# A change to a kernel

A Trainium2 kernel in raw Bass. Each change is traced through the code before it is run; then its result is given, and at the end why.

## The inputs

From the reference program:

~~~python
D_MODEL = 1024
BATCH = 1
SEQ = 512
DEPTH = 1
CHUNK = 64
Q_BLOCK = 128
POOL_WIDTH = D_MODEL // 2
POOL_WINDOWS = (2, 4, 8, 16)
N_POOL_GROUPS = len(POOL_WINDOWS)
POOL_GROUP = POOL_WIDTH // N_POOL_GROUPS
SB_HEAD_DIM = 64
SB_HEADS = (D_MODEL // 2) // SB_HEAD_DIM
SB_WIDTH = SB_HEADS * SB_HEAD_DIM
IN_WIDTH = POOL_WIDTH + 3 * SB_WIDTH
N_BRANCHES = 2
D_FF = 4 * D_MODEL
RMS_EPS = 1e-6
DEPTH_2 = 2
N_META = 16
N_A_LAYERS = DEPTH_2 // 2
N_B_LAYERS = DEPTH_2 - N_A_LAYERS
NORM_EPS = 1e-6
GDN_QK_HEADS = 8
GDN_V_HEADS = 16
GDN_DK = 128
GDN_DV = 128
GDN_CONV = 4
GDN_CHUNK = 64
GDN_QK_W = GDN_QK_HEADS * GDN_DK
GDN_V_W = GDN_V_HEADS * GDN_DV
GDN_CONV_W = 2 * GDN_QK_W + GDN_V_W
GDN_IN_W = GDN_CONV_W + GDN_V_W + 2 * GDN_V_HEADS
MLA_HEADS = 16
MLA_NOPE = 128
MLA_ROPE = 64
MLA_V = 128
MLA_Q_RANK = 256
MLA_KV_RANK = 128
MLA_QK = MLA_NOPE + MLA_ROPE
MLA_V_W = MLA_HEADS * MLA_V
MLA_IN_W = MLA_Q_RANK + MLA_V_W
ROPE_THETA = 10000.0
def setup_inputs(seed=0):
    out = dict(first_inputs(seed))
    for name, value in second_inputs(seed + 1).items():
        if name != "x":
            out[name + "_2"] = value
    return out
def setup_inputs(seed=0):
    import zlib
    import numpy as np
    out = dict(_drawn_inputs(seed))
    spreads = {}
    factors = {'pool_scale': 3.732,
     'b_gate': 8.0,
     'g_post_mix': 3.021,
     'g_pre_mlp': 3.278,
     'g_post_mlp': 3.426,
     'pre_norm_2': 2.696,
     'post_norm_2': 3.822,
     'gdn_out_norm_2': 5.064,
     'kv_norm_2': 5.725,
     'kv_latent_norm_2': 5.904,
     'mla_q_latent_norm_2': 8.0}
    for name, (base, spread) in spreads.items():
        noise = np.random.default_rng([zlib.crc32(name.encode()), seed]).standard_normal(out[name].shape)
        drawn = base * np.exp(spread * noise) if base else spread * noise
        out[name] = __import__('jax').numpy.asarray(drawn.astype(out[name].dtype))
    for name, factor in factors.items():
        out[name] = (out[name] * factor).astype(out[name].dtype)
    return out
~~~

## The kernel

This version passes the check below. Parts that the changes do not touch are left out, as marked.

~~~python
import concourse.bass as bass
import numpy as np
from concourse import mybir
from contextlib import ExitStack
F32 = mybir.dt.float32
FR = mybir.dt.float32r
BF16 = mybir.dt.bfloat16
ALU = mybir.AluOpType
ACT = mybir.ActivationFunctionType
AX = mybir.AxisListType
P = 128
D = 1024
KT = D // P
SEQ, META = 512, 16
T = META + SEQ
# ... lines 16 to 19 left out
NG = 4
HG = 4
UNITS = tuple((2 * p + a, i) for p in range(2) for a, i in
              ((0, 0), (1, 2), (0, 1), (1, 3), (1, 0), (0, 2), (1, 1), (0, 3)))
CHUNKS = 5
LATER = CHUNKS - 1
# ... lines 26 to 57 left out
HALVES = (slice(0, P // 2), slice(P // 2, P))
# ... lines 59 to 65 left out
def tokens(c):
    return (0, META) if c == 0 else (META + P * (c - 1), P)
def two(ap):
    return ap.rearrange("p (a b) -> p a b", a=2)
def build(nc, A, out):
    ctx = ExitStack()
    with ctx:
        def sb(name, cols, dt=F32):
            return ctx.enter_context(nc.sbuf_tensor(name, [P, cols], dt))
        raw = sb("raw", RING * PW)[:].rearrange("p (s n) -> p s n", s=RING)
        wsp = sb("wsp", RING * 2 * PW, FR)[:].rearrange("p (s h n) -> p s h n", s=RING, h=2)
        with nc.sbuf_tensor("y_late", [P, KT * T], FR) as late:
            YX = late[:].rearrange("p (h k t) -> p h k t", h=2, k=4)
# ... lines 79 to 84 stand in the diff
        def level_mask(l, n):
            at = mats[0:n, META_LEVELS, BLK * l:BLK * (l + 1)] if n == META else \
                mats[:, LANE_LEVELS + l - LANE_LEVEL, :]
            return at.unsqueeze(1).to_broadcast([n, HG, n])
# ... lines 89 to 95 stand in the diff
        qs_f = sb("qs_f", 1024)
        with nc.sbuf_tensor("wba_s", [P, 2 * 256 + 96], FR) as wba_all:
            pass
        wba_f = sb("wba_f", 2 * 256 + 96)
        wba_s = wba_all[:, 0:512].rearrange("p (h k n) -> p h k n", h=2, k=KT)
        ones_r = sb("ones_r", 2 * P, FR)[:].rearrange("p (m n) -> p m n", m=2)
        mats_b = sb("mats_b", 3 * P, BF16)[:].rearrange("p (m n) -> p m n", m=3)
        HS = sb("h_split", 2 * KT * T, FR)[:].rearrange("p (h k t) -> p h k t", h=2, k=KT)
        sm_all = sb("sm", 6 * CHUNKS * (16 + HG))
        sm = sm_all[:, 0:6 * CHUNKS * 16].rearrange("p (a c n) -> p a c n", a=6, c=CHUNKS)
        smg = sm_all[:, 6 * CHUNKS * 16:].rearrange("p (a c n) -> p a c n", a=6, c=CHUNKS)
        gate_rs = sm_all[:, 0:SEQ]
        cwg = sb("cwg", 32)
        negb = sb("negb", 16)
        tiny = sb("tiny", 16)
        F = sb("work", 9408)
        with nc.sbuf_tensor("y_split", [P, 2 * KT * T], FR) as yt:
            Y = yt[:].rearrange("p (h k t) -> p h k t", h=2, k=KT)
        OV = sb("ov", 2 * KT * T)
        with nc.sbuf_tensor("aux", [P, 3200], FR) as AUX:
            pass
        AX2 = sb("aux_f", 3200)
# ... lines 118 to 120 left out
        PS = ctx.enter_context(nc.psum_tensor("ps", [P, 8, 512], F32))
# ... lines 122 to 134 left out
        aprob = F[:, 2048 + 8 * SEQ:2048 + 8 * SEQ + 1280]
# ... lines 136 to 138 left out
        gate_home += [qs_f[:, 0:SEQ], qs_f[:, SEQ:2 * SEQ], F[:, 7424:7936], AX2[:, 2560:3072]]
        gate_home += [gates[:, m - 4, :] for m in range(8, 16)]
        TRI_OFF = [0, 512, 896, 1152]
        sph = AUX[:, 0:1280]
        spl = AUX[:, 1280:2560]
        PADC = 16
        pa, pb, pc = (F[:, 4096 + i * (PADC + SEQ):4096 + (i + 1) * (PADC + SEQ)] for i in range(3))
        pool_r = (F[:, 5680:5680 + SEQ], F[:, 8704:8704 + SEQ])
        POOL_BANKS = (0, 1, 2, 4)
        pool_c = tuple((AUX[:, i:i + 512], AUX[:, i + 512:i + 1024]) for i in (0, 1024))
# ... lines 149 to 152 left out
        br_a = (AX2[:, 0:512], AX2[:, 512:1024])
        br_b = (AX2[:, 1024:1536], AX2[:, 1536:2048])
        accT = F[:, 0:KT * T].rearrange("p (k t) -> p k t", k=KT)
        QKV = F[:, KT * T:2 * KT * T].rearrange("p (k t) -> p k t", k=KT)
        cv = (AX2[:, 0:3 + T], AX2[:, 532:532 + 3 + T])
# ... lines 158 to 163 stand in the diff
        TN = [quad(OV, 2560 + 512 * c) for c in range(CHUNKS)]
        AT = [quad(OV, 5120 + 512 * c) for c in range(CHUNKS)]
        U = [quad(AX2, 512 * c) for c in range(CHUNKS)]
        S = quad(OV, 7680)
        CL = (quad(F, 8448), quad(AX2, 2560))
# ... lines 169 to 175 left out
        def spread(t, c):
            return t.rearrange("p (c h j) -> p c h j", c=LATER, h=HG)[:, c - 1, :, :].unsqueeze(2)\
                .to_broadcast([P, HG, P // BLK, BLK])
        def by_block(ap):
            return ap.rearrange("p h (b j) -> p h b j", j=BLK)
        def block_mask(m):
            return mats[:, m, :].rearrange("p (b j) -> p b j", j=BLK).unsqueeze(1)\
                .to_broadcast([P, HG, P // BLK, BLK])
        VB, KD, R, VN, QD, SQO, RO = (quad(OV, 512 * i) for i in range(7))
        SD = quad(OV, 4112)
        zrow = (small[:, 0:T], wba_f[:, 0:T], F[:, 8448:8448 + T], AX2[:, 2560:2560 + T])
# ... lines 187 to 212 left out
        def sem(name):
            if name not in sems:
                sems[name] = ctx.enter_context(nc.semaphore(name))
            return sems[name]
# ... lines 217 to 220 left out
        def mat(i, n=P):
            return mats[0:n, i, 0:n]
# ... lines 223 to 226 left out
        def split_high(act, p, i=None, length=0):
# ... lines 228 to 232 left out
            act.activation(wsp[:, s, 0, :], raw[:, s, :], ACT.Copy).then_inc(hi_ready, 1)
        def split_low(pool, p, i=None, length=0):
            s = p % RING
            pool.wait_ge(hi_ready, turn(p + 1, i, length))
            pool.tensor_tensor(wsp[:, s, 1, :], raw[:, s, :], wsp[:, s, 0, :].bitcast(F32),
                               ALU.subtract).then_inc(lo_ready, 1)
# ... lines 239 to 316 left out
        def norm_rsqrt(act, tag, N, wide, b=4):
# ... lines 318 to 323 left out
            act.activation(dst, src, ACT.Ln, bias=col("eps")).then_inc(sem("norm_ln"), 1)
            act.wait_ge(sem("norm_ln"), nth(tag, 1, 1))
            act.activation(N["rs"], N["rs"], ACT.Exp, scale=-0.5).then_inc(sem("norm_rs"), 1)
# ... lines 327 to 340 left out
        def norm_high(act, tag, N, at):
            for kt in range(KT):
                act.wait_ge(sem("norm_scaled"), nth(tag, kt + 1, among=SPLITS))
                act.activation(at(0, kt), N["tmp"][kt % 2], ACT.Copy).then_inc(sem("norm_hi"), 1)
# ... lines 345 to 357 left out
        def gained_high(act, tag, kt, dst, src, gain, ready=None):
            if ready is not None:
                act.wait_ge(*ready)
            act.activation(dst, src, ACT.Copy, scale=col(gain, kt)).then_inc(sem("norm_hi"), 1)
        def gained_low(dve, tag, kt, dst, src, gain, hi):
            dve.wait_ge(sem("norm_hi"), nth(tag, kt + 1, among=SPLITS))
            dve.scalar_tensor_tensor(out=dst, in0=src, scalar=col(gain, kt), in1=hi.bitcast(F32),
                                     op0=ALU.mult, op1=ALU.subtract).then_inc(sem("norm_lo"), 1)
# ... lines 366 to 396 left out
        def sigmoid(act, count, buf, out_ap):
            act.wait_ge(sem("sig_min"), count)
            act.activation(buf, buf, ACT.Ln, bias=1.0).then_inc(sem("sig_ln"), 1)
            act.wait_ge(sem("sig_ln"), count)
            act.activation(out_ap, buf, ACT.Exp, scale=-1.0).then_inc(sem("sigmoid"), 1)
# ... lines 402 to 408 left out
        def gst(i, n, k):
            return i * n + k
        block = ctx.enter_context(nc.Block())
        @block.sync
        def _(sp):
            for q in range(4):
                sp.dma_start(X[:, 2 * q:2 * q + 2, META:T], A["x"][:, 2 * q:2 * q + 2, :]).then_inc(sem(f"x_in{q}"), 16)
            sp.dma_start(cols[:, :], A["cols"]).then_inc(sem("consts_in"), 16)
            sp.dma_start(mats[:, 0:NEG_TRIL_16, :], A["mats"][:, 0:NEG_TRIL_16, :]).then_inc(sem("consts_in"), 16)
            for p in range(RING):
                sp.dma_start(raw[:, p, :], A["w"][p]).then_inc(landed[p], 16)
            sp.dma_start(wp_raw, A["w_pool"]).then_inc(sem("small_in"), 16)
            sp.dma_start(wba_raw, A["w_ba"]).then_inc(sem("small_in"), 16)
# ... lines 422 to 428 stand in the diff
                sp.wait_ge(lo_ready, turn(p + 1, i, length))
                src = A["w"][p + RING] if i is None else \
                    A["w"][bass.ds(i * length + (p + RING), 1)].rearrange("a p n -> p (a n)")
                sp.dma_start(raw[:, p % RING, :], src).then_inc(landed[p % RING], 16)
            with sp.Fori(0, P_GDN // RING) as i:
                for s in range(RING):
                    refill(s, i, RING)
            def gdn_group(g, first):
                def weights(j):
                    refill(turn(*gdn_panel(j, g)))
                def m_out(c):
                    sp.wait_ge(sem("g_m1"), gst(g, CHUNKS, ORDER.index(c) + 1))
                    if not first:
# ... lines 442 to 448 stand in the diff
                weights(6)
                m_out(3)
                m_out(4)
                sp.wait_ge(sem("lanes_moved"), gst(g, ROWS_IN, M_OUT))
                if not first:
                    sp.wait_ge(sem("g_t16"), gst(g, LATER, 0))
# ... lines 455 to 460 stand in the diff
                sp.wait_ge(sem("lanes_moved"), gst(g, ROWS_IN, W_OUT))
                for a, dst in enumerate((row_w, row_wt)):
                    sp.dma_start(dst.rearrange("p (a j) -> p a j", j=BLK),
                                 w_home[a].rearrange("(a b) (i j) -> (b i) a j", b=P // BLK, i=BLK))\
                      .then_inc(sem("lanes_moved"), 16)
                for j in range(8, 12 if first else 16):
                    weights(j)
            gdn_groups(gdn_group)
            rest = STREAM - RING - (P_KV - RING)
            with sp.Fori(0, rest // RING) as i:
# ... lines 471 to 474 left out
            for k in range(KT):
                sp.wait_ge(*added("nD", k))
                sp.dma_start(out[:, k, :], X[:, k, META:T]).then_inc(sem("stored"), 16)
            sp.wait_ge(sem("stored"), 16 * KT)
        @block.gpsimd
        def _(pool):
# ... lines 481 to 486 left out
            pool.memset(F[:, 0:KT * SEQ], 0.0).then_inc(sem("acc_zero"), 1)
# ... lines 488 to 492 left out
            def gdn_group(g, first):
# ... lines 494 to 497 left out
                def eliminate(k):
# ... lines 499 to 506 left out
                    pool.tensor_tensor(below, below, tmp, ALU.subtract).then_inc(sem("g_lane"), 1)
# ... lines 508 to 510 left out
                if not first:
                    pool.wait_ge(sem("g_u16"), gst(g, LATER, 0))
# ... lines 513 to 527 left out
                for s, (l, c) in enumerate(STEPS):
                    n = tokens(c)[1]
                    if s == 0:
                        pool.wait_ge(sem("g_m1"), gst(g, CHUNKS, LATER))
# ... lines 532 to 567 left out
        def _(act):
# ... lines 569 to 571 left out
            act.activation(ones_r[:, 0, :], mats[:, NEG_TRI, :], ACT.Copy).then_inc(sem("const_act"), 1)
            act.activation(ones_r[:, 1, :], mats[:, NEG_ONES, :], ACT.Copy).then_inc(sem("const_act"), 1)
            act.activation(mats_b[:, 0, :], mats[:, IDENT, :], ACT.Copy).then_inc(sem("const_act"), 1)
            act.activation(mats_b[:, 1, :], mats[:, MASK_SB, :], ACT.Copy).then_inc(sem("const_act"), 1)
# ... lines 576 to 587 left out
            def pool_front(g):
# ... lines 589 to 591 left out
                act.activation(pa[:, PADC:], PS[:, POOL_BANKS[g], :], ACT.Copy).then_inc(sem("proj_ev"), 1)
# ... lines 593 to 596 left out
                act.activation(pool_c[g % 2][0], pool_r[g % 2], ACT.Copy).then_inc(sem("pool_hi"), 1)
            def pool_back(g):
                act.wait_ge(sem("pool_scaled"), g + 1)
                act.activation(Y[:, 0, g, REAL], pool_r[g % 2], ACT.Copy).then_inc(sem("pool_y"), 1)
# ... lines 601 to 605 left out
            def pair(i, first=False):
# ... lines 607 to 614 left out
                for j in range(2):
# ... lines 616 to 619 left out
                    for k in range(5):
                        if k < 4:
# ... lines 622 to 625 left out
                            act.activation(ab, PS[:, 7 - k, P * (3 - k):SEQ], ACT.Abs).then_inc(sem("att_abs"), 1)
                        if k:
                            c8, _, ab = step(k - 1)
                            act.wait_ge(sem("att_e"), c8)
                            act.activation(ab, ab, ACT.Ln, bias=1.0).then_inc(sem("att_ln"), 1)
                        if k < 4:
                            c8, _, ab = step(k)
                            act.wait_ge(sem("att_abs"), c8)
                            act.activation(ab, ab, ACT.Exp, scale=-1.0).then_inc(sem("att_e"), 1)
# ... lines 635 to 639 left out
                    for k in range(4):
                        st = 3 - k
                        act.wait_ge(sem("att_tri"), gst(i, 8, 4 * j + k + 1))
                        act.activation(aprob[:, TRI_OFF[st]:TRI_OFF[st] + SEQ - P * st],
                                       PS[:, 4 + st, P * st:SEQ], ACT.Exp).then_inc(sem("att_p"), 1)
# ... lines 645 to 653 left out
                act.activation(Y[:, 0, 4 + i, REAL], PS[:, 3, :], ACT.Copy).then_inc(sem("o_hi"), 1)
# ... lines 655 to 669 left out
            with act.Fori(0, 2) as i:
                for j in range(4):
                    split_high(act, P_BR + AHEAD + j, i, 4)
                    act.wait_ge(sem("br_sum"), gst(i, 4, j + 1))
                    act.activation(HS[:, 0, bass.ds(4 * i + j, 1), REAL].rearrange("p a t -> p (a t)"),
                                   br_a[j % 2], ACT.Copy).then_inc(sem("br_hi"), 1)
# ... lines 676 to 702 left out
                        square_ff(m - 1)
            with act.Fori(0, 3) as r:
                ff_round(r)
# ... lines 706 to 712 stand in the diff
            act.wait_ge(sem("ba_pe"), 1)
            act.activation(two(ba_f[0:32, :]), PS[0:32, 6:8, 0:HALF], ACT.Copy).then_inc(sem("ba_act"), 1)
            act.wait_ge(sem("ba_pe"), 2)
            act.activation(ba_e[:, 0, :, :], PS[:, 6, 0:160].rearrange("p (c n) -> p c n", c=CHUNKS)[:, :, 0:16],
                           ACT.Exp, scale=-1.0).then_inc(sem("ba_act"), 1)
            act.activation(al_e, rows_ab[:, 0:16], ACT.Exp).then_inc(sem("ba_act"), 1)
            act.wait_ge(sem("ba_dve"), 1)
            act.activation(ba_e[:, 2, :, :], ba_e[:, 1, :, :], ACT.Abs).then_inc(sem("ba_act"), 1)
            act.wait_ge(sem("ba_act"), 4)
            act.activation(ba_e[:, 2, :, :], ba_e[:, 2, :, :], ACT.Exp, scale=-1.0).then_inc(sem("ba_act"), 1)
            act.wait_ge(sem("ba_act"), 5)
            act.activation(ba_e[:, 2, :, :], ba_e[:, 2, :, :], ACT.Ln, bias=1.0).then_inc(sem("ba_act"), 1)
            act.wait_ge(sem("ba_pe"), 3)
            gcp = PS[:, 6, 0:160].rearrange("p (c a n) -> p c a n", c=CHUNKS, a=2)
            act.activation(sm[:, 2, :, :], gcp[:, :, 0, :], ACT.Copy).then_inc(sem("ba_act"), 1)
            act.activation(sm[:, 5, :, :], gcp[:, :, 1, :], ACT.Exp).then_inc(sem("ba_act"), 1)
            act.wait_ge(sem("ba_act"), 8)
# ... lines 730 to 735 stand in the diff
            def gdn_group(g, first):
                def split_ahead(j):
                    p, i, length = gdn_panel(j, g)
                    split_high(act, p + AHEAD, i, length)
                def bank(b, w, parts=P):
                    return PS[0:parts, b, :].rearrange("p (h n) -> p h n", h=HG)[:, :, 0:w]
                def conv_exp(t):
# ... lines 743 to 745 left out
                    act.activation(ee[t % 2], cv[t % 2][:, 0:T], ACT.Exp, scale=-1.0).then_inc(sem("sig_exp"), 1)
# ... lines 747 to 753 left out
                def l2_rsqrt(t):
# ... lines 755 to 758 left out
                    act.activation(two(l2r[t % 2]), acc2(6), ACT.Ln, bias=col("eps")).then_inc(sem("l2_ln"), 1)
                    act.wait_ge(sem("l2_ln"), c)
                    act.activation(l2r[t % 2], l2r[t % 2], ACT.Exp, scale=-0.5).then_inc(sem("l2_rs"), 1)
                def decays(c):
# ... lines 763 to 772 stand in the diff
                    act.wait_ge(sem("g_u0ps"), gst(g, 1, 1))
                    act.wait_ge(sem("g_act"), gst(g, 8, 8))
                    act.activation(U[0][0:META, :, 0:META], bank(4, META, META), ACT.Copy).then_inc(sem("g_u0"), 1)
                split_ahead(0)
# ... lines 777 to 814 left out
                for s, (l, c) in enumerate(STEPS):
# ... lines 816 to 823 left out
                    act.activation(QS[s % 2][0:rows, :, start:n],
                                   PS[0:rows, s % 2, :].rearrange("p (h n) -> p h n", h=HG)[:, :, start:n],
                                   ACT.Copy).then_inc(sem("g_qs"), 1)
# ... lines 827 to 830 left out
                def norm_o(c):
# ... lines 832 to 836 left out
                    act.activation(RO[:, :, 0:n], bank(2, n), ACT.Ln, bias=col("eps")).then_inc(sem("g_oln"), 1)
                    act.wait_ge(sem("g_oln"), at)
                    act.activation(RO[:, :, 0:n], RO[:, :, 0:n], ACT.Exp, scale=-0.5)\
                       .then_inc(sem("g_ro"), 1)
                def exp_z(t):
# ... lines 842 to 844 left out
                    act.activation(zsig, zrow[t], ACT.Exp, scale=-1.0).then_inc(sem("sig_exp"), 1)
                def sigmoid_z(t):
                    sigmoid(act, nth_z(g, t), zsig, zsig)
                def high_y(t):
                    act.wait_ge(sem("z_y0"), gst(g, 4, t + 1))
                    act.wait_ge(sem("z_y"), gst(g, 4, t + 1))
                    act.activation(YX[:, 0, t, :], zrow[t], ACT.Copy).then_inc(sem("z_hi"), 1)
                for c in range(CHUNKS):
                    n = tokens(c)[1]
                    at = gst(g, CHUNKS, c + 1)
                    if c:
# ... lines 856 to 862 stand in the diff
                        act.wait_ge(sem("g_o"), at - 1)
                    act.activation(VN[0:n, :, :], PS[0:n, 3, :].rearrange("p (h n) -> p h n", h=HG),
                                   ACT.Copy).then_inc(sem("g_vns"), 1)
# ... lines 866 to 870 left out
                    act.activation(SQO[:, :, 0:n], bank(4, n), ACT.Square).then_inc(sem("g_sqo"), 1)
# ... lines 872 to 882 left out
            def square_out(k):
                norm_square(act, "nC", lambda m: accT[:, m, :], NK, k, lambda m: (sem("g_add"), 8 * NG + m + 1))
# ... lines 885 to 887 left out
                square_out(k)
                if k % 2:
                    split_high(act, P_KV + k // 2)
# ... lines 891 to 896 stand in the diff
            split_high(act, P_KV + 3)
            for k in range(KT):
                gained_high(act, "n4", k, Y[:, 0, k, :], X[:, k, :], "kv_norm", ready=added("nC", k))
# ... lines 900 to 908 left out
            act.activation(two(rt[0]), acc2(0), ACT.Ln, bias=col("eps")).then_inc(sem("lat_act"), 1)
            act.wait_ge(sem("lat_act"), 2)
            act.activation(rt[0], rt[0], ACT.Exp, scale=-0.5).then_inc(sem("lat_act"), 1)
# ... lines 912 to 914 left out
            act.activation(ckv[:, 0, :], rt[1], ACT.Copy).then_inc(sem("lat_act"), 1)
            act.activation(gate_rs, NK["rs"][:, META:T], ACT.Copy).then_inc(sem("lat_act"), 1)
# ... lines 917 to 920 left out
            act.activation(qrs, PS[:, 3, :], ACT.Ln, bias=col("eps")).then_inc(sem("lat_act"), 1)
            act.wait_ge(sem("lat_act"), 8)
            act.activation(qrs, qrs, ACT.Exp, scale=-0.5).then_inc(sem("lat_act"), 1)
            for t in range(2):
                act.wait_ge(sem("lat_dve"), 10 + 2 * t)
                act.activation(cq[:, 0, t, :], qlat[t], ACT.Copy).then_inc(sem("lat_act"), 1)
            SCALE = float(192 ** -0.5)
            def mla_group(g, first):
# ... lines 929 to 933 left out
                def exp_z(t):
# ... lines 935 to 937 left out
                    act.activation(mzsig, mz[t], ACT.Exp, scale=-1.0).then_inc(sem("sig_exp"), 1)
                split_ahead(0)
                act.wait_ge(sem("m_kn"), gst(g, 1, 1))
                for h in range(HG):
                    act.activation(two(KN[:, h, :]), acc2(2 * h), ACT.Copy).then_inc(sem("kn_ev"), 1)
                split_ahead(1)
                act.wait_ge(sem("z_y"), gst(g, 4, 16))
                if not first:
                    for t in range(4):
                        act.activation(YM[:, 0, t, :], mz[t], ACT.Copy).then_inc(sem("z_hi"), 1)
# ... lines 948 to 989 left out
            for t in range(4):
                act.activation(YM[:, 0, t, :], mz[t], ACT.Copy).then_inc(sem("z_hi"), 1)
            for t in range(4):
                split_high(act, PANELS - 4 + AHEAD + t)
            norm_squares(act, "nD", lambda k: accT[:, k, REAL], N2r, ready=lambda k: (sem("m_add"), 8 * (NG + 1)))
            norm_rsqrt(act, "nD", N2r, False)
        @block.vector
        def _(dve):
# ... lines 998 to 1005 left out
            def bank(b, n, w, parts=HG):
                return PS[0:n, b, 0:parts * P].rearrange("p (h n) -> p h n", h=parts)[:, :, 0:w]
# ... lines 1008 to 1017 left out
            dve.tensor_tensor(wba_s[:, 1, :, :], wba_raw.rearrange("p (k n) -> p k n", k=KT),
                              wba_s[:, 0, :, :].bitcast(F32), ALU.subtract).then_inc(sem("wp_lo"), 1)
# ... lines 1020 to 1022 left out
            def pool_front(g):
# ... lines 1024 to 1038 left out
                dve.scalar_tensor_tensor(out=r, in0=src[:, PADC:], scalar=1.0 / w, in1=pa[:, PADC:],
                                         op0=ALU.mult, op1=ALU.subtract).then_inc(sem("pool_a"), 1)
# ... lines 1041 to 1063 left out
            with dve.Fori(0, 4) as i:
                for j in range(2):
                    for k in range(4):
# ... lines 1067 to 1075 left out
                        dve.tensor_tensor(spl[:, o:o + n], SPF[k % 2][:, 0:n], sph[:, o:o + n].bitcast(F32),
                                          ALU.subtract).then_inc(sem("att_lo"), 1)
# ... lines 1078 to 1084 left out
                dve.tensor_tensor(Y[:, 1, bass.ds(4 + i, 1), REAL].rearrange("p a t -> p (a t)"), PS[:, 3, :],
                                  Y[:, 0, bass.ds(4 + i, 1), REAL].rearrange("p a t -> p (a t)").bitcast(F32),
                                  ALU.subtract).then_inc(sem("o_lo"), 1)
# ... lines 1088 to 1113 left out
            def ff_round(r, last=False):
                for m in range(8):
# ... lines 1116 to 1120 left out
                    dve.tensor_tensor(Y[:, 1, m, REAL], relu2[b], Y[:, 0, m, REAL].bitcast(F32), ALU.subtract)\
# ... lines 1122 to 1128 left out
                        norm_sum_step(dve, "nB", N1, m - 1)
            with dve.Fori(0, 3) as r:
                ff_round(r)
# ... lines 1132 to 1138 stand in the diff
            dve.wait_ge(sem("ba_act"), 2)
            dt_row = rows_ab[:, 16:32].unsqueeze(1).to_broadcast([P, CHUNKS, 16])
            dve.tensor_tensor(ba_e[:, 1, :, :], ba[:, :, 16:32], dt_row, ALU.add).then_inc(sem("ba_dve"), 1)
            dve.tensor_scalar(ba_e[:, 0, :, :], ba_e[:, 0, :, :], 1.0, None, ALU.add).then_inc(sem("ba_dve"), 1)
            dve.wait_ge(sem("ba_dve"), 2)
            dve.reciprocal(sm[:, 0, :, :], ba_e[:, 0, :, :]).then_inc(sem("ba_dve"), 1)
            dve.wait_ge(sem("ba_act"), 6)
            dve.wait_ge(sem("ba_dve"), 1)
            dve.scalar_tensor_tensor(out=ba_e[:, 1, :, :], in0=ba_e[:, 1, :, :], scalar=0.0,
                                     in1=ba_e[:, 2, :, :], op0=ALU.max, op1=ALU.add).then_inc(sem("ba_dve"), 1)
            dve.wait_ge(sem("ba_dve"), 4)
            dve.wait_ge(sem("ba_act"), 3)
            dve.tensor_tensor(ba_e[:, 1, :, :], ba_e[:, 1, :, :],
                              al_e.unsqueeze(1).to_broadcast([P, CHUNKS, 16]), ALU.mult).then_inc(sem("ba_dve"), 1)
            dve.wait_ge(sem("ba_dve"), 5)
            dve.tensor_scalar(sm[:, 1, :, :], ba_e[:, 1, :, :], -1.0, None, ALU.mult).then_inc(sem("ba_dve"), 1)
            gcp = PS[:, 6, 0:160].rearrange("p (c a n) -> p c a n", c=CHUNKS, a=2)
            dve.wait_ge(sem("ba_act"), 8)
            dve.tensor_tensor(sm[:, 4, :, :], gcp[:, :, 1, :], sm[:, 2, :, :], ALU.subtract)\
               .then_inc(sem("ba_dve"), 1)
# ... lines 1159 to 1165 stand in the diff
                    p, i, length = gdn_panel(j, g)
                    dve.wait_ge(used, turn(p + 1, i, length))
                dve.tensor_copy(smg[:, :, :, :].rearrange("p a c n -> p (a c) n"),
                                sm[:, :, :, bass.ds(4 * g, 4)].rearrange("p a c n -> p (a c) n"))\
                   .then_inc(sem("g_smg"), 1)
                dve.tensor_copy(cwg[:, :], conv_w[:, bass.ds(32 * g, 32)]).then_inc(sem("g_smg"), 1)
                dve.wait_ge(sem("g_smg"), gst(g, 2, 2))
# ... lines 1173 to 1225 left out
                def attend_mask(c):
# ... lines 1227 to 1229 left out
                    dve.tensor_tensor(a, a, mat_h(TRI_U, n), ALU.mult).then_inc(sem("g_at2"), 1)
# ... lines 1231 to 1332 left out
                def gate_y(t, c):
# ... lines 1334 to 1336 left out
                    dve.scalar_tensor_tensor(out=zrow[t][:, r], in0=QKV[:, 4 + t, r], scalar=col("out_norm"),
                                             in1=zrow[t][:, r], op0=ALU.mult, op1=ALU.mult)\
                       .then_inc(sem("z_y0") if c < LATER else sem("z_y"), 1)
# ... lines 1340 to 1353 left out
                for c in range(CHUNKS):
# ... lines 1355 to 1385 left out
                    if c:
# ... lines 1387 to 1390 left out
                        dve.wait_ge(sem("g_eg"), later)
# ... lines 1392 to 1397 left out
                    if c < LATER:
                        dve.wait_ge(sem("g_su"), gst(g, LATER, c + 1))
                        if c:
                            dve.wait_ge(sem("g_s1"), gst(g, LATER - 1, c))
                            dve.tensor_tensor(S, SD, bank(5, P, P), ALU.add).then_inc(sem("g_s"), 1)
                        else:
                            dve.tensor_copy(S, bank(5, P, P)).then_inc(sem("g_s"), 1)
# ... lines 1405 to 1419 left out
            for m in range(8):
                if m % 2 == 0:
                    dve.wait_ge(used, P_KV - 4 + m // 2 + 1)
                dve.wait_ge(sem("g_add"), 8 * (NG - 1) + m + 1)
# ... lines 1424 to 1450 left out
                low_in(k)
            dve.wait_ge(used, P_KV + 3)
            dve.wait_ge(sem("norm_rs"), nth("n4", 1, 1))
# ... lines 1454 to 1459 stand in the diff
            dve.tensor_tensor(rk[0], rk[0], rk[1], ALU.add).then_inc(sem("lat_dve"), 1)
            dve.wait_ge(sem("lat_dve"), 4)
            dve.tensor_tensor(krope, rk[0], NK["rs"], ALU.mult).then_inc(sem("lat_dve"), 1)
            def scaled_latent(t):
                dve.wait_ge(used, P_KV + 3 + t + 1)
                dve.tensor_tensor(qlat[t], PS[:, 6 + t, :], NK["rs"][:, META:T], ALU.mult).then_inc(sem("lat_dve"), 1)
# ... lines 1466 to 1470 left out
            dve.tensor_tensor(ckv[:, 1, :], rt[1], ckv[:, 0, :].bitcast(F32), ALU.subtract)\
               .then_inc(sem("lat_dve"), 1)
            scaled_latent(1)
            for t in range(2):
# ... lines 1475 to 1478 left out
                dve.tensor_tensor(cq[:, 1, t, :], qlat[t], cq[:, 0, t, :].bitcast(F32), ALU.subtract)\
# ... lines 1480 to 1485 left out
            def mla_group(g, first):
# ... lines 1487 to 1520 left out
                def add_out(m):
                    if m % 2:
                        panel_used(7 + m // 2)
                    else:
                        dve.wait_ge(sem("out_half"), gst(g, 4, 4 * (NG - 1) + m // 2 + 1 - 4))
# ... lines 1526 to 1580 left out
        def _(pe):
            def quads(b, h, n, w):
                return PS[0:n, b, h * P:h * P + w]
# ... lines 1584 to 1728 left out
            last.then_inc(sem("ba_pe"), 1)
            pe.wait_ge(sem("ba_act"), 1)
            for c in range(CHUNKS):
                o = tokens(c)[0]
                last = pe.transpose(PS[:, 6, 32 * c:32 * c + 32], ba_f[0:32, o:o + P], mat(IDENT, 32))
            last.then_inc(sem("ba_pe"), 1)
            pe.wait_ge(sem("ba_dve"), 6)
            gcp = PS[:, 6, 0:160].rearrange("p (c a n) -> p c a n", c=CHUNKS, a=2)
            for n, cs in ((META, slice(0, 1)), (P, slice(1, CHUNKS))):
# ... lines 1738 to 1743 stand in the diff
                    pe.wait_ge(lo_ready, turn(p + 1, i, length))
                def part(j, kt):
                    return panel(gdn_panel(j, g)[0], kt)
# ... lines 1747 to 1753 left out
                def l2_sum(t):
                    pe.wait_ge(sem("l2_sq"), gst(g, 4, t + 1))
                    if t:
                        pe.wait_ge(sem("l2_ln"), gst(g, 4, t))
                    for a in range(2):
# ... lines 1759 to 1770 stand in the diff
                        if c == 0:
                            dst = PS[0:n, 4, (t + q) * P:(t + q) * P + n]
                        else:
# ... lines 1774 to 1777 left out
                def level_0():
                    n = META
                    pe.wait_ge(sem("g_t0"), gst(g, 1, 1))
                    carry_wait(pe, n)
                    for h in range(HG):
                        last = pe.transpose(quads(4, h, n, n), TN[0][0:n, h, 0:n], mat(IDENT, n))
                    last.then_inc(sem("g_u0ps"), 1)
# ... lines 1785 to 1791 stand in the diff
                decay_rows(6, 1).then_inc(sem("g_gr"), 1)
                decay_rows(7, 2).then_inc(sem("g_gr"), 1)
                if not first:
# ... lines 1795 to 1797 left out
                if not first:
                    pe.wait_ge(sem("g_s"), gst(g, LATER, 0))
                    pe.wait_ge(sem("g_store"), gst(g, CHUNKS, 0))
                decay_rows(4, 3).then_inc(sem("g_gr"), 1)
                decay_rows(5, 4).then_inc(sem("g_gr"), 1)
# ... lines 1803 to 1805 left out
                pe.wait_ge(sem("g_eabs"), gst(g, CHUNKS * HG, 2 * HG))
# ... lines 1807 to 1813 left out
                pe.wait_ge(sem("g_eabs"), gst(g, CHUNKS * HG, 3 * HG))
# ... lines 1815 to 1817 left out
                pe.wait_ge(sem("g_eabs"), gst(g, CHUNKS * HG, 4 * HG))
# ... lines 1819 to 1824 left out
                l2_sum(3)
                pe.wait_ge(sem("g_conv"), gst(g, 8, 5))
                project(6, 0)
                pe.wait_ge(sem("g_conv"), gst(g, 8, 6))
# ... lines 1829 to 1835 stand in the diff
                pe.wait_ge(sem("g_conv"), gst(g, 8, 7))
                project(8, 0)
                pe.wait_ge(sem("l2_ln"), gst(g, 4, 4))
                project(9, 6)
                last_of = {}
                def blocks(l, c):
                    n = tokens(c)[1]
                    whole = l != LEVELS - 1
                    return n, slice(0, n if whole else n // 2), slice(0 if whole else n // 2, n)
                def join(s):
# ... lines 1846 to 1853 left out
                    elif c:
                        pe.wait_ge(sem("g_t16"), gst(g, LATER, ORDER.index(c) + 1))
# ... lines 1856 to 1884 left out
                for s, (l, c) in enumerate(STEPS):
# ... lines 1886 to 1889 left out
                    elif c:
                        pe.wait_ge(sem("g_u16"), gst(g, LATER, ORDER.index(c) + 1))
# ... lines 1892 to 1912 left out
                    if s == 1:
                        pe.wait_ge(sem("g_at"), gst(g, CHUNKS, 1))
                        pe.wait_ge(sem("g_eabs"), gst(g, CHUNKS * HG, CHUNKS * HG))
# ... lines 1916 to 1924 left out
                def norm_o(c):
# ... lines 1926 to 1928 left out
                    if c < CHUNKS - 1:
                        pe.wait_ge(sem("g_eg"), gst(g, LATER, c + 1))
# ... lines 1931 to 1977 left out
                        decay_rows(2, c).then_inc(sem("g_gr2"), 1)
# ... lines 1979 to 2221 left out
def host_layout(inp):
# ... lines 2223 to 2304 left out
    rope = np.stack([np.tile(cos, (4, 1)), np.tile(np.concatenate([-sin, sin]), (2, 1))], axis=1)
# ... lines 2306 to 2312 left out
def kernel(**inputs):
# ... lines 2314 to 2317 left out
    A = {k[3:]: nc.dram_tensor(k, v.shape, mybir.dt.from_np(v.dtype), kind="ExternalInput").ap()
# ... lines 2319 to 2324 left out
~~~

## The check

Each version is built for the chip and then run in the instruction-level simulator with its race detector on. The run must end, and the outputs must be finite and agree with the reference within bounds. A version can fail by a data race, a semaphore race, a deadlock, NaN or inf, wrong values, a read of memory that it has not written, or a refusal by the build. The simulator fills memory that was never written with NaN and refuses most reads of bytes that still belong to an earlier tile. The race detector takes semaphore waits and drains, with what follows from them, as order. Queue order serves between TensorE's matmuls and transposes, except in the row-tile case below; on another engine it does not order a compute instruction's write after an earlier compute instruction's read, whatever the distance. It also counts as data races, when nothing orders them, two engines on one PSUM bank and 32-partition quadrant, reads included; two matmuls from different row tiles of one tiling mode into one bank and quadrant; and two Pool instructions in which different Q7 cores both read or both write the same 16 partitions, the cores being counted from each operand's start partition. A wait on an engine's compute instruction covers its earlier compute instructions. Most reads of SBUF or PSUM bytes last written under another tensor's name are refused, padding included.

## Change 1, to the kernel above

~~~diff
--- before.py
+++ after.py
@@ -79,6 +79,7 @@
         X = sb("x_res", KT * T)[:].rearrange("p (k t) -> p k t", k=KT)
         x_home = nc.dram_tensor("x_home", (P, KT, T), F32).ap()
         m_home = nc.dram_tensor("m_home", (LATER * HG, 8 * SKEW), F32).ap()
+        g_home = nc.dram_tensor("g_home", (2, P, P), F32).ap()
         w_home = nc.dram_tensor("w_home", (2, P, BLK * BLK), F32).ap()
         mats_all = sb("mats", (NMAT + 1) * P)
         mats = mats_all[:, 0:NMAT * P].rearrange("p (m n) -> p m n", m=NMAT)
@@ -89,7 +90,10 @@
         cols = sb("cols", NCOL)
         conv_w = sb("conv_w", NG * 32)
         rows_ab = sb("rows_ab", 32)
-        rope = sb("rope", 2 * T)[:].rearrange("p (a t) -> p a t", a=2)
+        with nc.sbuf_tensor("decay_r", [P, 2 * T], FR) as decay_t:
+            GR = decay_t[:, 0:2 * SEQ].rearrange("p (b n) -> p b n", b=2)
+        rope_t = sb("rope", 2 * T)
+        rope = rope_t[:].rearrange("p (a t) -> p a t", a=2)
         small = sb("small", 768)
         with nc.sbuf_tensor("wp_s", [P, 1024], FR) as wpt:
             wp_s = wpt[:].rearrange("p (h n) -> p h n", h=2)
@@ -158,6 +162,7 @@
         ee = (AX2[:, 1064:1064 + T], AX2[:, 1592:1592 + T])
         l2s = (OV[:, 2560:2560 + T], OV[:, 3088:3088 + T])
         l2r = (OV[:, 3616:3616 + T], OV[:, 4144:4144 + T])
+        decay_split = AUX[:, 2560:2816].rearrange("p (a t) -> p a t", a=2)
         def quad(t, at):
             return t[:, at:at + 512].rearrange("p (h n) -> p h n", h=HG)
         M = [quad(OV, 512 * c) for c in range(CHUNKS)]
@@ -422,7 +427,6 @@
             sp.dma_start(X[:, :, 0:META], A["meta"]).then_inc(sem("late_in"), 16)
             sp.dma_start(conv_w[:, :], A["conv"]).then_inc(sem("late_in"), 16)
             sp.dma_start(rows_ab[:, :], A["rows"]).then_inc(sem("late_in"), 16)
-            sp.dma_start(rope, A["rope"]).then_inc(sem("late_in"), 16)
             sp.dma_start(mats[:, NEG_TRIL_16:NMAT, :], A["mats"][:, NEG_TRIL_16:NMAT, :])\
               .then_inc(sem("late_in"), 16)
             def refill(p, i=None, length=0):
@@ -442,7 +446,21 @@
                         sp.wait_ge(sem("lanes_moved"), gst(g, ROWS_IN, 0))
                     sp.dma_start(m_home[HG * (c - 1):HG * c, 0:P * P].rearrange("h (p n) -> p h n", p=P), M[c])\
                       .then_inc(sem("lanes_moved"), 16)
-                for j in range(6):
+                def decays_in(g):
+                    for c in range(LATER):
+                        sp.dma_start(rope_t[32 * c:32 * c + 2, SEQ * (g % 2):SEQ * (g % 2 + 1)]
+                                     .rearrange("a (h t) -> a h t", h=HG),
+                                     g_home[:, 32 * c + HG * g:32 * c + HG * g + HG, :])\
+                          .then_inc(sem("rows_moved"), 16)
+                weights(0)
+                weights(1)
+                if first:
+                    sp.wait_ge(sem("ba_dve"), 9)
+                    sp.dma_start(g_home.rearrange("a p t -> p a t"), AX2[:, 2560:2816].rearrange("p (a t) -> p a t", a=2))\
+                      .then_inc(sem("rows_moved"), 16)
+                    sp.wait_ge(sem("rows_moved"), 16)
+                    decays_in(0)
+                for j in range(2, 6):
                     weights(j)
                 m_out(1)
                 m_out(2)
@@ -455,6 +473,9 @@
                 sp.dma_start(lane(lane_w), m_home.rearrange("a (b r) -> (a b) r", r=SKEW)[:, 0:P * BLK]
                              .rearrange("l (i n) -> l i n", n=P)[:, :, 0:BLK]).then_inc(sem("lanes_moved"), 16)
                 weights(7)
+                if g < NG - 1:
+                    sp.wait_ge(sem("g_gr2"), gst(g, LATER, 0))
+                    decays_in(g + 1)
                 sp.wait_ge(sem("g_lane"), gst(g, LANE_OPS, LANE_OPS))
                 sp.dma_start(w_home[0], lane_w).then_inc(sem("lanes_moved"), 16)
                 sp.dma_start(w_home[1], lane_wt).then_inc(sem("lanes_moved"), 16)
@@ -706,7 +727,7 @@
             ff_round(3, last=True)
             square_ff(7)
             norm_rsqrt(act, "nB", N1, False)
-            act.wait_ge(sem("late_in"), 80)
+            act.wait_ge(sem("late_in"), 64)
             norm_squares(act, "n3", lambda k: X[:, k, :], N2, ready=lambda k: added("nB", k))
             norm_rsqrt(act, "n3", N2, True)
             norm_high(act, "n3", N2, hs(ALL))
@@ -730,6 +751,8 @@
             act.activation(sm[:, 3, :, :], sm[:, 2, :, :], ACT.Exp).then_inc(sem("ba_act"), 1)
             act.wait_ge(sem("ba_dve"), 7)
             act.activation(sm[:, 4, :, :], sm[:, 4, :, :], ACT.Exp).then_inc(sem("ba_act"), 1)
+            act.wait_ge(sem("ba_pe"), 4)
+            act.activation(decay_split[:, 0, :], PS[:, 7, 0:P], ACT.Copy).then_inc(sem("ba_act"), 1)
             for k in range(KT):
                 act.wait_ge(*added("nB", k))
             act.dma_start(x_home, X).then_inc(sem("x_moved"), 16)
@@ -763,10 +786,12 @@
                     n = tokens(c)[1]
                     k = ORDER.index(c)
                     e = AT[c][0:n, :, 0:n]
+                    act.wait_ge(sem("g_smg"), gst(g, 2, 1))
                     act.wait_ge(sem("g_gr"), gst(g, CHUNKS, k + 1))
                     for h in range(HG):
                         act.activation(e[:, h, :], PS[0:n, DECAY_BANK[c], h * P:h * P + n], ACT.Abs,
-                                       scale=-1.0, bias=smg[0:n, 2, c, h:h + 1]).then_inc(sem("g_eabs"), 1)
+                                       scale=1.0 if c else -1.0,
+                                       bias=smg[0:n, 2, c, h:h + 1]).then_inc(sem("g_eabs"), 1)
                     act.wait_ge(sem("g_eabs"), gst(g, CHUNKS * HG, (k + 1) * HG))
                     act.activation(e, e, ACT.Exp, scale=-1.0).then_inc(sem("g_e"), 1)
                 def level_0():
@@ -856,7 +881,7 @@
                         act.wait_ge(sem("g_gr2"), gst(g, LATER, c))
                         if c > 1:
                             act.wait_ge(sem("g_o"), at - 1)
-                        act.activation(QD[:, :, 0:n], bank(2, n), ACT.Exp).then_inc(sem("g_eg"), 1)
+                        act.activation(QD[:, :, 0:n], bank(2, n), ACT.Exp, scale=-1.0).then_inc(sem("g_eg"), 1)
                         norm_o(c - 1)
                     act.wait_ge(sem("g_vn"), at)
                     if c:
@@ -891,6 +916,8 @@
             act.wait_ge(used, P_KV)
             for q in range(4):
                 act.dma_start(X[:, 2 * q:2 * q + 2, :], x_home[:, 2 * q:2 * q + 2, :]).then_inc(sem(f"x_in{q}"), 16)
+            act.wait_ge(sem("g_gr2"), LATER * NG)
+            act.dma_start(rope, A["rope"]).then_inc(sem("rows_moved"), 16)
             square_out(6)
             square_out(7)
             norm_rsqrt(act, "nC", NK, True)
@@ -1132,7 +1159,7 @@
             ff_round(3, last=True)
             norm_sum_step(dve, "nB", N1, 7)
             norm_add(dve, "nB", lambda k: acc1[:, k, :], "g_post_mlp", N1, REAL)
-            dve.wait_ge(sem("late_in"), 80)
+            dve.wait_ge(sem("late_in"), 64)
             dve.memset(tiny[:, 8:9], 0.0).then_inc(sem("g_add"), 8)
             norm_apply(dve, "n3", lambda k: X[:, k, :], "pre_norm_0", N2, hs(ALL))
             ba = PS[:, 6, 0:160].rearrange("p (c n) -> p c n", c=CHUNKS)
@@ -1159,7 +1186,9 @@
             dve.wait_ge(sem("ba_act"), 9)
             dve.tensor_tensor(sm[:, 3, :, :], sm[:, 3, :, :], sm[:, 0, :, :], ALU.mult).then_inc(sem("ba_dve"), 1)
             dve.wait_ge(sem("ba_dve"), 8)
-            dve.wait_ge(sem("ba_act"), 10)
+            dve.wait_ge(sem("ba_act"), 11)
+            dve.tensor_tensor(decay_split[:, 1, :], PS[:, 7, 0:P], decay_split[:, 0, :].bitcast(F32), ALU.subtract)\
+               .then_inc(sem("ba_dve"), 1)
             dve.wait_ge(sem("acc_zero"), 2)
             def gdn_group(g, first):
                 def tile_used(j):
@@ -1454,6 +1483,7 @@
             dve.tensor_tensor(two(rt[1]), acc2(0), two(NK["rs"]), ALU.mult).then_inc(sem("lat_dve"), 1)
             low_in(6)
             low_in(7)
+            dve.wait_ge(sem("rows_moved"), 16 + 64 * NG + 16)
             dve.tensor_tensor(two(rk[0]), acc2(2), two(rope[:, 0, :]), ALU.mult).then_inc(sem("lat_dve"), 1)
             dve.tensor_tensor(two(rk[1]), acc2(4), two(rope[:, 1, :]), ALU.mult).then_inc(sem("lat_dve"), 1)
             dve.wait_ge(sem("lat_dve"), 3)
@@ -1738,6 +1768,10 @@
                 for a, m in enumerate((TRI_U, ONES)):
                     last = pe.matmul(gcp[:, cs, a, :], mats[0:n, m, :], sm[0:n, 1, cs, :], start=True, stop=True)
             last.then_inc(sem("ba_pe"), 1)
+            for c in range(1, CHUNKS):
+                last = pe.matmul(PS[32 * (c - 1):32 * (c - 1) + 16, 7, 0:P], sm[:, 1, c, :], mat(TRI_U),
+                                 start=True, stop=True)
+            last.then_inc(sem("ba_pe"), 1)
             def gdn_group(g, first):
                 def ready(j):
                     p, i, length = gdn_panel(j, g)
@@ -1759,12 +1793,14 @@
                         last = pe.matmul(PS[:, 6 + a, 0:HALF], mat(ONES),
                                          l2s[t % 2][:, a * HALF:(a + 1) * HALF], start=True, stop=True)
                     last.then_inc(sem("l2_ps"), 1)
+                def meta_decay_rows(b):
+                    for h in range(HG):
+                        last = pe.matmul(quads(b, h, P, META), smg[0:META, 1, 0, h:h + 1].to_broadcast([META, P]),
+                                         mat(TRI_U, META), start=True, stop=True)
+                    return last
                 def decay_rows(b, c):
-                    n = tokens(c)[1]
-                    for h in range(HG):
-                        last = pe.matmul(quads(b, h, P, n), smg[0:n, 1, c, h:h + 1].to_broadcast([n, P]),
-                                         mat(TRI_U, n), start=True, stop=True)
-                    return last
+                    r = slice(32 * (c - 1), 32 * (c - 1) + 2)
+                    return pe.matmul(PS[:, b, :], ones_r[r, 1, :], GR[r, g % 2, :], start=True, stop=True)
                 def grams(b, c, t):
                     o, n = tokens(c)
                     for q in range(2):
@@ -1785,7 +1821,7 @@
                 if not first:
                     pe.wait_ge(sem("g_vb"), gst(g, CHUNKS, 0))
                 project(0, 0)
-                pe.wait_ge(sem("g_smg"), gst(g, 2, 2))
+                pe.wait_ge(sem("rows_moved"), 16 + 64 * (g + 1))
                 if not first:
                     pe.wait_ge(sem("z_copy"), gst(g, 4, 0))
                     pe.wait_ge(sem("g_add"), gst(g, 8, 0))
@@ -1829,7 +1865,8 @@
                 project(7, 2, 0, 4)
                 pe.wait_ge(sem("l2_done"), gst(g, 4, 4))
                 pe.wait_ge(sem("g_m1"), gst(g, CHUNKS, 4))
-                decay_rows(5, 0).then_inc(sem("g_gr"), 1)
+                pe.wait_ge(sem("g_smg"), gst(g, 2, 1))
+                meta_decay_rows(5).then_inc(sem("g_gr"), 1)
                 grams(4, 0, 0).then_inc(sem("g_kk"), 1)
                 grams(4, 0, 2).then_inc(sem("g_kq"), 1)
                 project(7, 2, 4)
~~~

### Trace

1. Hunks in order.
   - New DRAM `g_home` (2,128,128).
   - `decay_r` (FR, [P, 2*T]) is opened and closed, then `rope_t` of equal size. `GR` is a view of the first.
   - `decay_split` is `AUX[:, 2560:2816]`.
   - The sync queue loses the rope load from `late_in`. It gains one store to `g_home`, `decays_in`, and the semaphore `rows_moved`.
   - `late_in` 80 becomes 64 on ACT and DVE.
   - ACT copies bank 7 into `decay_split` (`ba_act` 11), waits on `g_smg` in `decays`, changes `scale` in two places, and loads rope late.
   - DVE writes the low half (`ba_dve` 9) and waits on `rows_moved` before using rope.
   - PE adds four matmuls into bank 7 (`ba_pe` 4). It splits `decay_rows` into a meta form and a K=2 form over `ones_r` and `GR`, and waits on `rows_moved`.

2. Counts of the set-up semaphores. `late_in` now has meta, conv, rows and mats, 4 × 16 = 64, matching both waits. `ba_act` was last waited at 10; the new copy makes 11, and DVE waits for 11. `ba_dve` was waited at 8; the DVE subtraction makes 9, and the sync queue waits for 9. `ba_pe` 4 follows the new matmuls. PE → ACT → DVE → SP is a chain with no back edge. PE's next dependence, `rows_moved` at 16 + 64 = 80, sits after `project(0, 0)`. The sync queue issues `weights(0)` and `weights(1)` first; nothing printed makes those depend on the K=2 matmuls.

3. Bank 7 in set-up. Does anything still read it when the new matmuls write? ACT's read of `PS[0:32, 6:8, 0:HALF]` gives `ba_act` 1, and PE executed `pe.wait_ge(sem("ba_act"), 1)` before. Output rows are 0–15, 32–47, 64–79 and 96–111, all with K=128, so column tiles and not row tiles differ. ACT reads all 128 partitions, so rows 16–31 of each quadrant are old data. Is that data used? `decays_in` takes rows `32 * c + HG * g` to +4; for g=0 c=0 that is 0:4, for g=3 c=3 it is 108:112. The stale rows never leave `g_home`. ACT and DVE read the bank in turn, through `ba_act` 11.

4. Arithmetic and signs. `sm[:, 1, c, :]` as stationary and TRI_U as moving give 16 rows of running sums over 128 tokens. High plus low are the two partitions, and `ones_r[r, 1, :]` is NEG_ONES, so the bank holds minus the sum. `scale=1.0 if c else -1.0` with the same bias gives the same absolute difference for c ≥ 1. Chunk 0 keeps the positive form through `meta_decay_rows`. The `g_gr2` reader uses `scale=-1.0`. The values close.

5. Shapes and row tiles. For c=1, r is 0:2; for c=4, 96:98; moving is `GR[r, g % 2, :]`, 512 columns, one bank. Row tiles differ with c, but the first banks are 6, 7, 4, 5, all different. Bank 2 is reused for c=1..4, with the `g_eg` wait printed in PE's `norm_o`. That pairing is partly left out and is not guessed at.

6. `rows_moved` as a race question. The `g_home` store makes 16, then 64 per group. Group 1's four loads are issued in group 0 after `m_out`, and `m_out` waits on group 0's `g_m1`. Those grams come after PE passed 80, through PE's queue, so loads of g+1 cannot count toward g's 64. A middle trip, g=1: SP waits `g_gr2` ≥ 4 before filling slot 0 for g=2; slot 0 was group 0's, whose four `g_gr2` matmuls are then done. Last trip, g=3: no load. Final rope: 16 + 256 + 16 = 288 = `16 + 64 * NG + 16`. ACT waits `g_gr2` at 16 before overwriting, and DVE waits 288. The count holds.

7. Under which name are the bytes written and read? First transfer: ACT and DVE write `decay_split`, which is `AUX`, tensor `aux`. The sync queue then reads
   `AX2[:, 2560:2816].rearrange("p (a t) -> p a t", a=2)`,
   which is tensor `aux_f`. The `with` block of `aux` has closed and `aux_f` of equal size follows, so the bytes coincide as intended. But the last writer of those bytes is the name `aux`, and the reader names `aux_f`. Does any printed line rewrite them as `aux_f` in between? The only operations between are ACT's copy, DVE's subtraction (both to `decay_split`) and the wait for `ba_dve` 9. None does.

8. Second transfer: `decays_in` writes `rope_t[32 * c:32 * c + 2, ...]`, tensor `rope`. PE reads `GR`, tensor `decay_r`. No instruction anywhere in the printed diff writes through `decay_t`. So `GR` is never written under its own name, and its bytes were last written as `rope`.

9. Is the crossing harmless because the printed code aliases elsewhere? `Y`/`OV` and `YX`/`X` also share bytes. Their printed reads, however, come from the name that wrote them, with a dtype change spelled `.bitcast(F32)` on the same handle, as in `sph[:, o:o + n].bitcast(F32)`. Here the check's rule applies directly: most reads of SBUF bytes last written under another tensor's name are refused. The dtype reason for the aliasing is visible: the Trainium skill's DMA page says a float32r destination always casts, and a cast needs the GpSimd queue. That explains the intent but does not change which name wrote the bytes.

10. Remaining places. DVE's rope reads use name `rope`, written by ACT's late DMA as `rope`. `meta_decay_rows` uses `smg`, after `g_smg`. CL[1] and zrow[3] reuse `AX2` at 2560 only later, after work that depends on PE's `rows_moved` wait, so the store has finished reading. Group index `g` is used in a Python slice; `gdn_groups` is left out. On SP it already feeds `A["w"][p + RING]` with a computed integer, so an integer is consistent there.

11. Weighing. Ordering, counts, signs and shapes hold in what is printed. The two cross-name reads occur on every schedule. The first met is the store to `g_home`, which reads `aux_f` over bytes written as `aux`; behind it stands PE's `GR`. The forecast is a refused read at the `g_home` store; the doubt is only whether aliasing of this kind is tolerated for equal placements.

Verdict before the run: it reads memory that it has not written, or goes out of bounds (chance of passing: 17 in 100).

### Result

The version read memory that it had not written, or went out of bounds.

~~~text
RuntimeError: Attempt to read data for sbuf tensor aux_f (id: 32) accessed memory that's potentially conflicting with
  - aux (line 119, 
~~~

## Trying a fix

Step 7 found it: the refused `aux_f` read is the `g_home` store over bytes `decay_split` wrote as `aux`; the message is cut at `line 119`. Step 8's `GR` over `rope` is the same slip. Each reader must use its writer's name.

~~~diff
--- before.py
+++ after.py
@@ -91,7 +91,6 @@
         conv_w = sb("conv_w", NG * 32)
         rows_ab = sb("rows_ab", 32)
-        with nc.sbuf_tensor("decay_r", [P, 2 * T], FR) as decay_t:
-            GR = decay_t[:, 0:2 * SEQ].rearrange("p (b n) -> p b n", b=2)
         rope_t = sb("rope", 2 * T)
+        GR = rope_t[:, 0:2 * SEQ].rearrange("p (b n) -> p b n", b=2)
         rope = rope_t[:].rearrange("p (a t) -> p a t", a=2)
         small = sb("small", 768)
@@ -457,5 +456,5 @@
                 if first:
                     sp.wait_ge(sem("ba_dve"), 9)
-                    sp.dma_start(g_home.rearrange("a p t -> p a t"), AX2[:, 2560:2816].rearrange("p (a t) -> p a t", a=2))\
+                    sp.dma_start(g_home.rearrange("a p t -> p a t"), decay_split.bitcast(F32))\
                       .then_inc(sem("rows_moved"), 16)
                     sp.wait_ge(sem("rows_moved"), 16)
@@ -1801,5 +1800,5 @@
                 def decay_rows(b, c):
                     r = slice(32 * (c - 1), 32 * (c - 1) + 2)
-                    return pe.matmul(PS[:, b, :], ones_r[r, 1, :], GR[r, g % 2, :], start=True, stop=True)
+                    return pe.matmul(PS[:, b, :], mats[r, NEG_ONES, :], GR[r, g % 2, :], start=True, stop=True)
                 def grams(b, c, t):
                     o, n = tokens(c)
~~~

The store now reads `aux` through a same-size F32 view, and `GR` views `rope`, the name its DMAs write. `GR` is therefore F32, so its stationary operand becomes the F32 source of `ones_r`. Space and counts do not change. The open risks are the 512-column F32 matmul at K=2 and an ordering fault that the early refusal hid, since the moved rows never ran. The counts recounted in the trace favour a pass. Chance of passing: 72 in 100.

The patched version passed the check.

The pass confirms that the program gets through with both readers under their writers' names and the counts as they were. The store hunk moves the same bytes, so there the patch only quiets the name check. The matmul gives up its float32r operands, though the high and low rows remain. No run tested a hunk alone, and the patched version was not run on a chip.

## Why change 1 failed

The check's rule decides the case: most reads of SBUF or PSUM bytes last written under another tensor's name are refused, and the `g_home` store's read is one of them. It is the check's own account of memory, and it counts even where the two tensors lie at the same place. Before the change the rope load and its readers used one name, and no transfer read the decay rows, which PE made from `smg` and `mats`.

On a chip likely only the checker objects: names do not exist there, 3200 four-byte columns lie over 3200, and the store follows `ba_dve` 9, whose subtraction follows `ba_act` 11. Equal placement is read from the code and the message, not from a printed address.

The trace in hindsight. Step 7 decided it, and step 8 named the second crossing, which the failing run never reached. Recounted: `late_in` 4 × 16 = 64, `rows_moved` 16 + 64 = 80 for the first group and 16 + 64 × 4 + 16 = 288 at the end, and group rows 108:112 for the last pair.

The doubt in step 11, whether aliasing of equal placement is tolerated, is settled for the store: it is refused. The patched version has neither crossing, so no run tested the second one. Steps 5, 6, 9 and 10 rest partly on left-out lines; the pass is consistent with them in the simulator. The patched `decay_rows` takes F32 operands, so the pass says nothing of the float32r matmul that step 5 traced.

To carry over. When a change uses two tensors that overlay the same SBUF bytes, check that each read goes through the name that last wrote those bytes. Where only the dtype has to differ, a `.bitcast` view keeps that name.
